# A change to a kernel

A Trainium2 kernel in Tile for eight cores. Each change is traced through the code before it is run; then its result is given, and at the end why.

## The inputs

From the reference program:

~~~python
D_MODEL = 1024
BATCH = 1
SEQ = 256
DEPTH = 2
GRID_W = 64
MLSTM_HEADS = 4
MLSTM_HD = 128
MLSTM_W = MLSTM_HEADS * MLSTM_HD
MLSTM_CHUNK = 64
CONV_W = 5
ATTN_HEADS = 8
KV_HEADS = 2
ATTN_HD = 64
ATTN_W = ATTN_HEADS * ATTN_HD
KV_W = KV_HEADS * ATTN_HD
Q_BLOCK = 128
ROPE_BASE = 10000.0
N_GROUPS = 4
EXPERTS_PER_GROUP = 8
N_EXPERTS = N_GROUPS * EXPERTS_PER_GROUP
TOP_K = 2
EXPERT_HIDDEN = 512
NORM_EPS = 1e-6
SPLIT_SIZES = (MLSTM_W, MLSTM_W, MLSTM_W, MLSTM_W, 4 * MLSTM_HEADS, ATTN_W, KV_W, KV_W, D_MODEL, D_MODEL)
IN_W = sum(SPLIT_SIZES)
kernel_name = 'hybrid_mlstm_gqa_hmoe_encoder'
~~~

The reference program's inputs, by name, type and shape, before any split over the cores:

~~~text
x: bfloat16 [1, 256, 1024]
c: bfloat16 [1, 1024]
w_ada: bfloat16 [2, 1024, 6144]
b_ada: bfloat16 [2, 6144]
norm1_g: bfloat16 [2, 1024]
w_in: bfloat16 [2, 1024, 4880]
b_in: bfloat16 [2, 4880]
conv_w: bfloat16 [2, 5, 1, 1024]
conv_b: bfloat16 [2, 1024]
mlstm_norm_g: bfloat16 [2, 512]
q_norm_g: bfloat16 [2, 64]
k_norm_g: bfloat16 [2, 64]
w_branch_m: bfloat16 [2, 512, 1024]
w_branch_a: bfloat16 [2, 512, 1024]
w_out: bfloat16 [2, 1024, 1024]
norm2_g: bfloat16 [2, 1024]
w_router_group: bfloat16 [2, 1024, 4]
b_router_group: bfloat16 [2, 4]
w_router_expert: bfloat16 [2, 1024, 32]
b_router_expert: bfloat16 [2, 32]
w_gate: bfloat16 [2, 32, 1024, 512]
w_up: bfloat16 [2, 32, 1024, 512]
w_down: bfloat16 [2, 32, 512, 1024]
final_norm_g: bfloat16 [1024]
~~~

## The kernel

This version passes the check below. Parts that the changes do not touch are left out, as marked.

~~~python
import numpy as np
import ml_dtypes
from concourse import mybir
import concourse.bass as bass
BF = mybir.dt.bfloat16
F32 = mybir.dt.float32
I32 = mybir.dt.int32
A = mybir.ActivationFunctionType
O = mybir.AluOpType
X = mybir.AxisListType.X
G8 = [list(range(8))]
AX = ("core_a", "core_b", "hbm")
# ... lines 13 to 23 stand in the diff
    return {
        "x": (None, None, AX),
        "norm1_g": (None, AX),
        "norm2_g": (None, AX),
        "final_norm_g": (AX,),
        "w_branch_m": (None, None, AX),
        "w_branch_a": (None, None, AX),
        "w_out": (None, None, AX),
# ... lines 32 to 46 left out
    S = np.concatenate([-np.sin(angr), np.sin(angr), -np.sin(angc), np.sin(angc)], 1)
# ... lines 48 to 65 left out
def kernel(tc, ins, outs):
    nc = tc.nc
    V, S, P, T = nc.vector, nc.scalar, nc.gpsimd, nc.tensor
    cf_n, cb_n, pf_n, mk_n = _tables()
    cf_d, cb_d, pf_d, mk_d = [nc.inline_tensor(a, name=n) for a, n in ((cf_n, "t_cf"), (cb_n, "t_cb"), (pf_n, "t_pf"), (mk_n, "t_mk"))]
    sp = nc.sync
    pid = sp.partition_id()
# ... lines 73 to 78 left out
    def mm(out, lhsT, rhs, start, stop):
        T.matmul(out, lhsT, rhs, start=start, stop=stop)
    with tc.sbuf_pool(name="sb", bufs=1) as sb, tc.sbuf_pool(name="wk", bufs=1) as wk, \
            tc.sbuf_pool(name="wm", bufs=12) as wmp, tc.psum_pool(name="ps", bufs=8) as psp:
        _n = [0]
        def ps(shape, dtype=F32):
            _n[0] += 1
            return psp.tile(shape, dtype, name="p%d" % _n[0], tag="bank")
        def pt(n, name, r=None):
            f = wt([128, n // 2] if r is None else [128, r, n // 2], F32, name)
            return f, f[:].bitcast(BF)
        def st(shape, dtype, name):
            return sb.tile(shape, dtype, name=name)
        def wt(shape, dtype, name):
            _n[0] += 1
            return wk.tile(shape, dtype, name="%s_%d" % (name, _n[0]), tag=TAG.get(name, name))
# ... lines 95 to 100 left out
        xt = wt([128, 2, 128], BF, "xt")
        rows = st([36, 128], BF, "rows")
        rowl = st([15, 128], BF, "rowl")
        rowb = st([1, 2, NA], BF, "rowb")
# ... lines 105 to 108 left out
        win, wbm, wba, wo, wmt = {}, {}, {}, {}, {}
        ad = S.dma_start
        gd_ = P.dma_start
        mhalf = st([128, 8], F32, "mhalf")
        V.memset(mhalf[:], -0.5)
# ... lines 114 to 120 stand in the diff
        ad(out=xt[:], in_=ins["x"][0].rearrange("(t p) f -> p t f", p=128))
        S.activation(th8[:], mhalf[:], A.Tanh)
        ad(out=rowa[2:3, :], in_=ins["norm1_g"][0:1, :])
        ad(out=rowa[0:2, :], in_=ins["b_ada"].rearrange("l (m d) -> m l d", m=6)[0:2, 0, bass.ds(apid * 128, 128)])
        for m in range(2):
            sp.dma_start(out=wada[:, :, m, :],
                         in_=ins["w_ada"][0, :, bass.ds(pid * 128 + m * 1024, 128)].rearrange("(k p) f -> p k f", p=128))
        sp.dma_start(out=cf[:, 0:256], in_=cf_d[:, 0:256])
        sp.dma_start(out=qkg[:, :, 0:64], in_=ins["q_norm_g"][:, :].unsqueeze(0))
        sp.dma_start(out=qkg[:, :, 64:128], in_=ins["k_norm_g"][:, :].unsqueeze(0))
        gh_, gk_ = gpid // 2, gpid // 4
        d = 0
        for off, n in ((2064 + gpid * 64, 64), (2576 + gk_ * 64, 64), (2704 + gk_ * 64, 64), (2048, 16), (1024 + gh_ * 128, 128)):
            gd_(out=rowb[:, :, d:d + n], in_=bin_[:, bass.ds(off, n)].unsqueeze(0))
            d += n
        for i, off in enumerate((gh_ * 128, 512 + gh_ * 128, 1536 + gh_ * 128, 2832 + gpid * 128, 3856 + gpid * 128)):
            gd_(out=rows[26 + 2 * i:28 + 2 * i, :], in_=bin_[:, bass.ds(off, 128)])
        def conv_loads():
            for i in range(2):
                gd_(out=rows[2 + 12 * i:12 + 12 * i, :], in_=ins["conv_w"][:, :, 0, bass.ds(gh_ * 128 + 512 * i, 128)].rearrange("l j d -> (l j) d"))
                gd_(out=rows[12 + 12 * i:14 + 12 * i, :], in_=ins["conv_b"][:, bass.ds(gh_ * 128 + 512 * i, 128)])
            gd_(out=rows[0:2, :], in_=ins["mlstm_norm_g"][:, bass.ds(gh_ * 128, 128)])
        def load_win(l, a, b):
            d = 0
            hp, kp = pid // 2, pid // 4
            for i, (off, n) in enumerate(((2064 + pid * 64, 64), (2576 + kp * 64, 64), (2704 + kp * 64, 64), (2048, 16),
                           (1024 + hp * 128, 128), (hp * 128, 128), (512 + hp * 128, 128), (1536 + hp * 128, 128),
                           (2832 + pid * 128, 128), (3856 + pid * 128, 128))):
                if a <= i < b:
                    sp.dma_start(out=win[l][:, :, d:d + n],
                                 in_=ins["w_in"][l, :, bass.ds(off, n)].rearrange("(k p) f -> p k f", p=128))
                d += n
        win[0] = wt([128, 8, NW], BF, "win")
        load_win(0, 0, 5)
        conv_loads()
        wad2 = wmp.tile([128, 8, 512], BF, name="wad2", tag="wm")
        wad1 = []
# ... lines 158 to 164 stand in the diff
                        sp.dma_start(out=ws[e][:].rearrange("p (k h) f -> p k h f", h=2)[:, k:k + 2, h, :],
                                     in_=ins["w_down"][l, e].rearrange("(k p) (h f) -> p k h f", p=128, h=2)[:, k:k + 2, h, :])
            for e in range(4):
                wmt[l, 2, e] = ws[e]
# ... lines 169 to 196 stand in the diff
            nm = ("w_gate", "w_up", "w_down")[kind]
# ... lines 198 to 204 stand in the diff
                    src = src.rearrange("(k p) (h f) -> p k h f", p=128, h=2)
                    for k in range(4):
                        sp.dma_start(out=w[:, 2 * k:2 * k + 2, :], in_=src[:, k])
                else:
                    src = src.rearrange("(k p) f -> p k f", p=128)
                    for a, b in ((0, 1), (1, 3), (3, 4), (4, 5), (5, 7), (7, 8)):
                        sp.dma_start(out=w[:, a:b, :], in_=src[:, a:b, :])
                wmt[l, kind, e] = w
# ... lines 213 to 220 left out
        S.activation(th8[:], c8[:, 0:8], A.Tanh, scale=0.5)
# ... lines 222 to 241 left out
        def mods(ws, out, bias):
            mods_ev(*mods_mm(ws), out, bias)
# ... lines 244 to 254 left out
        def allgather(pairs, mid=None):
            with tc.collective(replica_groups=G8, shared_outs=[o[:] for o, _, _ in pairs], sems=len(pairs)) as cc:
                incs = []
                for (o, i, pat), sm in zip(pairs, cc.sems):
                    incs.append(cc.remote_dma_broadcast_einops(o[:], i[:], remote_sem=sm, repeat=pat))
                if mid is not None:
                    mid()
                for (o, i, pat), sm, inc in zip(pairs, cc.sems, incs):
                    cc.wait_inc(sm, inc, acquire=[o[:]])
# ... lines 264 to 268 left out
        def warm(src, n, w=512):
            p = ps([128, 512])
            for i in range(n):
                mm(p[:, 0:w], identb, src[:, 0:w], True, True)
        def weave(chains, known={}):
            free, done, now, ask, live, need, last = {}, dict(known), {}, {}, 0, set(), {}
            for i, g in enumerate(chains):
                now[i], ask[i] = 0.0, next(g, None)
            while any(a is not None for a in ask.values()):
                best = None
                for i, a in ask.items():
                    if a is None:
                        continue
                    if a[0] in ("bank", "free", "set"):
                        best = (-1.0, i, 0.0)
                        break
                    if i in need and live >= 8:
                        continue
                    if any(n not in done for n in a[2:]):
                        continue
                    t = max([now[i] + (0.0 if last.get(i) == a[0] == "T" else LAT.get(last.get(i), 0.0)), free.get(a[0], 0.0)] + [done[n] for n in a[2:]])
                    if best is None or t < best[0] - 0.05:
                        best = (t, i, t)
                _, i, t = best
                a = ask[i]
                if a[0] == "set":
                    done[a[1]] = now[i] + LAT.get(last.get(i), 0.0)
                elif a[0] == "free":
                    live -= 1
                elif a[0] == "bank":
                    need.add(i)
                else:
                    if i in need:
                        need.discard(i)
                        live += 1
                    free[a[0]] = t + a[1]
                    now[i], last[i] = t + a[1], a[0]
                ask[i] = next(chains[i], None)
        colv = st([128, 51], F32, "colv")
        prep = {}
        mall = st([128, 2, 48], F32, "mall")
        sh1 = st([128, 8, 2], BF, "sh1")
        tsum = st([128, 2, 2], F32, "tsum")
        sel = st([36, 2, 10], BF, "sel")
# ... lines 313 to 337 left out
        def consts(l, shv, shc):
            w = win[l]
            pcb = ps([128, 512])
            for k in range(8):
                for h in range(2):
                    mm(pcb[:, 0:NA], shc(k, h).to_broadcast([128, 128]), w[:, k, 0:NA], k == 0 and h == 0, False)
            mm(pcb[:, 0:NA], onesb[0:1, :], rowb[0:1, l, :], False, True)
            return pcb
        def consts_ev(pcb):
            cbc = wt([128, NA], F32, "cbc")
            S.copy(cbc[:], pcb[:, 0:NA])
            return cbc
        def tap_sums():
# ... lines 351 to 373 stand in the diff
            s2 = wt([128, 8, 2], BF, "s2")
            V.tensor_copy(s2[:, :, 0], sh2)
            V.tensor_tensor(s2[:, :, 1], sh2, s2[:, :, 0], O.subtract)
# ... lines 377 to 383 left out
        def pick(l, lo_, hi_):
# ... lines 385 to 388 left out
            V.tensor_reduce(modt[:, l, lo_:hi_], tmp[:], X, O.add)
        def send_x(l, xs, mid=None):
            n = 518 if l == 0 else 516
            pay_, pay = pt(n, "pay0")
# ... lines 393 to 395 left out
            S.activation(sq[:], xs[:], A.Square)
# ... lines 397 to 403 left out
            ev_, ev = pt(n, "ev0", 8)
            allgather([(ev_, pay_, "R p f -> S p R f")], mid and (lambda: mid(pay)))
            dln = wt([128, 1], F32, "dln")
            S.activation(dln[:], pay[:, 0:1], A.Softplus)
            return ev, pay
        def layer(l, xs, ev, pre):
            w = win[l]
            tap = lambda i, j: colv[:, 17 + 12 * i + 5 * l + j:18 + 12 * i + 5 * l + j]
            def projT(j):
                p = ps([128, 256])
                for k in range(8):
                    for h in range(2):
                        mm(p[:], w[:, k, NA + 128 * j:NA + 128 * j + 128], ev[:, k, h * 256:(h + 1) * 256],
# ... lines 417 to 426 stand in the diff
            def c_g(j):
                yield "bank",
                p = ps([128, 256])
                yield from col_steps(p[:], j, lambda k, h: ev[:, k, h * 256:(h + 1) * 256], 256, 4, "qh", "vm", "tho")
                tmp = wt([128, 256], F32, "tg%d" % j)
# ... lines 432 to 438 stand in the diff
            def c_mods():
                yield "bank",
                yield "T", .85, "ct", "xa"
# ... lines 442 to 444 left out
                V.tensor_copy(colv[:, 0:15], pm[:, 256:271])
                mods_ev(pm, n, paym[:, 256:264].bitcast(F32), colv[:, 0:4])
                yield "free",
            def c_rstd():
                ss = wt([128, 2], F32, "ss")
                yield "V", .09
                V.tensor_reduce(ss[:], ev[:, :, 512:516].bitcast(F32).rearrange("p r t -> p t r"), X, O.add)
# ... lines 452 to 457 left out
                st_["rstd"] = rstd
                yield "set", "rstd"
# ... lines 460 to 464 left out
                rbs = wt([128, 256], F32, "rbs")
# ... lines 466 to 485 left out
            def c_tok():
# ... lines 487 to 489 left out
                if l == 0:
# ... lines 491 to 496 left out
                    yield "free",
                else:
                    st_["cbc"] = pre[0]
                    yield "set", "cc"
                yield "set", "cbc"
                for t in range(2):
                    yield "V", .35, "rstd"
                    V.scalar_tensor_tensor(xa[:, t, 0:208], pa[:, t, :], st_["rstd"][:, t:t + 1], st_["cbc"][:, 0:208], O.mult, O.add)
                yield "free",
                yield "set", "xa"
            def c_const():
                if l == 0:
                    yield "bank",
                    yield "T", .2, "cc"
                    pcv = ps([128, 512])
                    mm(pcv[:, 15:51], rows[:], identb[0:36, 0:36], True, True)
                    yield "V", .12, "xa"
                    V.tensor_copy(colv[:, 15:51], pcv[:, 15:51])
                    yield "free",
                    yield "V", .3
                    tap_sums()
# ... lines 518 to 531 stand in the diff
                yield "S", .1, "xa"
                S.activation(sp_[:].unsqueeze(3), gx[:, :, :, 1, bass.ds(ahp, 1)], A.Softplus, scale=-1.0)
                st_["sp"] = sp_
                yield "set", "sp0"
                gi = wt([128, 2, 2], F32, "gi")
                yield "S", .1
                S.copy(gi[:].unsqueeze(3), gx[:, :, :, 0, bass.ds(ahp, 1)])
                yield "bank",
                yield "T", .95
# ... lines 541 to 549 left out
                yield "bank",
                yield "T", 1.2
# ... lines 552 to 595 left out
                V.tensor_tensor(kp[:, 2:258], p[:], st_["rbs"][:], O.mult)
# ... lines 597 to 613 left out
            def c_q():
# ... lines 615 to 619 left out
                V.tensor_tensor(qp[:, bass.ds(4 - vhalf * 4, 132)], p[:], st_["rbs"][:, bass.ds(vhalf * 124, 132)], O.mult)
# ... lines 621 to 631 left out
                S.activation(th[:], acc[:], A.Tanh, scale=0.5)
                yield "V", .2
                V.scalar_tensor_tensor(acc[:], th[:], 1.0, acc[:], O.add, O.mult)
                st_["qh"] = acc
                yield "set", "qh"
            def c_v():
                yield "bank",
                pv_ = ps([128, 2, NA - 208])
                yield from tok_steps(pv_, 208, NA, "xa", "ct")
                for t in range(2):
                    yield "V", .26
                    V.scalar_tensor_tensor(xa[:, t, 208:NA], pv_[:, t, :], st_["rstd"][:, t:t + 1], st_["cbc"][:, 208:NA], O.mult, O.add)
                yield "free",
                yield "set", "vm"
            def c_o():
                yield "bank",
                pmo = ps([128, 128])
                yield from col_steps(pmo[:], 2, lambda k, h: ev[:, k, bass.ds(thalf * 128 + h * 256, 128)], 128, 2, "xa", "ct")
                mo = wt([128, 128], F32, "mo")
                yield "V", .2, "rbs"
# ... lines 652 to 658 stand in the diff
            def c_attn():
                xq = xa[:, :, 0:128]
                sqa = wt([128, 2, 128], F32, "sqa")
                yield "S", .31, "xa"
                S.activation(sqa[:], xq, A.Square)
                ssq = wt([128, 4], F32, "ssq")
                yield "V", .34
                V.tensor_reduce(ssq[:], sqa[:].rearrange("p t (a f) -> p (t a) f", f=64), X, O.add)
# ... lines 667 to 671 left out
                st_["rq"] = rq
                yield "set", "rq"
            def c_prep():
                if l == 0:
                    yield "bank",
                    yield "T", .2
# ... lines 678 to 684 left out
            def c_rope():
# ... lines 686 to 689 left out
                rb = wt([128, 2, 128], F32, "rb")
# ... lines 691 to 696 left out
                ra = wt([128, 2, 128], F32, "ra")
# ... lines 698 to 701 left out
                ro = wt([128, 2, 2, 64], F32, "ro")
# ... lines 703 to 770 left out
            def c_mix():
# ... lines 772 to 789 left out
                At = wt([128, 256], F32, "At")
# ... lines 791 to 820 left out
                yield "free",
# ... lines 822 to 824 left out
                yield "free",
# ... lines 826 to 828 left out
                yield "V", .2, "tho"
                V.scalar_tensor_tensor(hs[:], st_["tho"][:], 1.0, hs[:], O.add, O.mult)
                yield "bank",
                yield "T", .3
# ... lines 833 to 837 left out
                yield "free",
                yield "S", .2
                S.copy(paym[:, 0:128], hn[:])
# ... lines 841 to 846 stand in the diff
                evy = wt([128, 4 * (256 + 264)], F32, "evy")
                eva_ = evy[:, 0:1024].rearrange("p (r f) -> p r f", r=8)
                evm_ = evy[:, 1024:1024 + 4 * ne].rearrange("p (r f) -> p r f", r=8)
# ... lines 850 to 857 stand in the diff
                    mm(pa_[:], wba[l][:, r, :], eva[:, r, :], r == 0, r == 7)
                mg = wt([128, 256], F32, "mg")
                V.scalar_tensor_tensor(mg[:], sg[4][:], 1.0, pa_[:], O.add, O.mult)
                pm_ = ps([128, 2, 128])
                for r in range(4):
                    for h in range(2):
                        mm(pm_[:], wbm[l][:, r, :], evm[:, 2 * r:2 * r + 2, h * 128:(h + 1) * 128],
                           r == 0 and h == 0, r == 3 and h == 1)
                mg2 = wt([128, 256], F32, "mg2")
                V.scalar_tensor_tensor(mg2[:], sg[3][:], 1.0, pm_[:].rearrange("p a b -> p (a b)"), O.add, O.mult)
                V.tensor_tensor(mg[:], mg[:], mg2[:], O.add)
                n2 = 512
                pay2_, pay2 = pt(n2, "pay2")
# ... lines 871 to 877 stand in the diff
                    pick(0, 2, 6)
                    V.scalar_tensor_tensor(G[:, 0, 1:2], modt[:, 0, 4:5], 1.0, colv[:, 12:13], O.add, O.mult)
                crb = router_consts(l)
                gh = wt([128, 1], F32, "gh")
                V.tensor_scalar(gh[:], modt[:, l, 2:3], 0.5, None, O.mult)
                warm(pay2, 16 if l == 0 else 20, 256)
                po = ps([128, 256])
# ... lines 885 to 893 stand in the diff
                V.tensor_scalar(u2[:], xm[:], G[:, l, 1:2], None, O.mult)
                sq = wt([128, 256], F32, "sq")
                S.activation(sq[:], xm[:], A.Square)
# ... lines 897 to 926 stand in the diff
                rsqrt(rs2[:], ms2[:], 2)
                ri2 = wt([128, 2], F32, "ri2")
                V.tensor_tensor(ri2[:], ms2[:], rs2[:], O.mult)
                lg = wt([128, 2, 36], F32, "lg")
                for t in range(2):
                    V.scalar_tensor_tensor(lg[:, t, :], ls[:, t, 0:36], rs2[:, t:t + 1], crb[:], O.mult, O.add)
                gm = wt([128, 2], F32, "gm")
                V.tensor_reduce(gm[:], lg[:, :, 0:4], X, O.max)
# ... lines 935 to 939 left out
                S.activation(ge[:], gd[:], A.Exp)
# ... lines 941 to 962 left out
                cw = wt([128, 2, 4], F32, "cw")
# ... lines 964 to 977 left out
                def count():
# ... lines 979 to 982 left out
                    V.tensor_reduce(cmx[:], pcn[:], X, O.max)
# ... lines 984 to 987 left out
                    V.tensor_reduce(no[:], ov[:], X, O.add)
# ... lines 989 to 993 left out
                ED = F32 if l == 0 else BF
                rsrc = wt([128, 8, 256], ED, "rsrc")
                moeb = wt([128, 2, 2048], BF, "moeb")
                xg = moeb[:, 0].rearrange("p (h k f) -> p h k f", h=2, k=8)
                rw = moeb[:, 1].rearrange("p (h f) -> p h f", h=2)
                te = lambda a: a.rearrange("p t e -> p (t e)").unsqueeze(2).to_broadcast([128, 8, 32])
# ... lines 1000 to 1005 stand in the diff
                    ohri = wt([128, 2, 128], F32, "ohri")
                    V.tensor_tensor(ohri[:], ohb[:], ri2[:].unsqueeze(2).to_broadcast([128, 2, 128]), O.mult)
                    if first:
                        nis.append(count())
# ... lines 1010 to 1018 stand in the diff
                    for t in range(2):
                        mm(prr[:], onesf, ohri[:, t, :], t == 0, t == 1)
                    rrow = wt([128, 128], F32, "rrow")
                    S.copy(rrow[:], prr[:])
# ... lines 1023 to 1025 left out
                    for t in range(2):
                        mm(pw[:, 1:2], ohri[:, t, :], onesf[:, 0:1], t == 0, t == 1)
                    xps = {}
                    for k in range(0, 8, 2):
                        if nh == 1:
                            for k_ in (k, k + 1):
                                V.scalar_tensor_tensor(xg[:, 0, k_, :], rrow[:], sh2[:, k_:k_ + 1], pxg[k_ // 4][:, k_ % 4, :], O.mult, O.add)
# ... lines 1033 to 1035 left out
                        for k_ in (k, k + 1):
                            V.scalar_tensor_tensor(xp[:, k_ % 4, :], rrow[:], sh2[:, k_:k_ + 1], pxg[k_ // 4][:, k_ % 4, :], O.mult, O.add)
                        S.copy(xg[:, 0, k:k + 2, :], xp[:, k % 4:k % 4 + 2, :])
# ... lines 1039 to 1048 left out
                    for kind, pp_ in ((0, pg_), (1, pu_)):
                        for k in range(8):
                            for h in range(nh):
                                for e in range(4):
                                    T.matmul(pp_[32 * e:32 * e + 32, :], xg[:, h, k, 32 * e:32 * e + 32], wmt[l, kind, e][:, k, :],
                                             start=(k == 0 and h == 0), stop=(k == 7 and h == nh - 1), tile_position=(0, 32 * e))
                    if first:
                        weights()
                    ohw = wt([128, 2, 128], F32, "ohw")
# ... lines 1058 to 1065 stand in the diff
                    poT = ps([128, 2, 128], BF)
                    for t in range(2):
                        T.transpose(poT[:, t, :], ohb[:, t, :], identb)
                    for t in range(2):
                        mm(pw[:, 0:1], ohw[:, t, :], onesf[:, 0:1], t == 0, t == 1)
# ... lines 1071 to 1073 left out
                    for hf in range(2):
                        V.tensor_tensor(tha[:, hf * 256:hf * 256 + 256], tha[:, hf * 256:hf * 256 + 256], pu_[:, hf * 256:hf * 256 + 256], O.mult)
                        pat.append(ps([128, 2, 128]))
                        for f in range(2):
                            T.transpose(pat[hf][:, f, :], tha[:, (2 * hf + f) * 128:(2 * hf + f + 1) * 128], identf)
                        S.copy(at[:, 0, 2 * hf:2 * hf + 2], pat[hf][:])
                    if nh == 2:
                        for hf in range(2):
                            V.tensor_tensor(at[:, 1, 2 * hf:2 * hf + 2], pat[hf][:], at[:, 0, 2 * hf:2 * hf + 2], O.subtract)
# ... lines 1083 to 1092 stand in the diff
                            k = q * 2 + kk
                            for h in range(nh):
                                mm(pcb_[:, kk, :], rw[:, h, k * 128:(k + 1) * 128], ohT[:], h == 0, h == nh - 1)
                        if not first:
                            V.tensor_tensor(rsrc[:, 2 * q:2 * q + 2, :], rsrc[:, 2 * q:2 * q + 2, :], pcb_[:], O.add)
                        elif q == 3:
                            V.tensor_copy(rsrc[:, 7, :], pcb_[:, 1])
                            S.copy(rsrc[:, 6, :], pcb_[:, 0])
                        elif q % 2 == 0:
                            S.copy(rsrc[:, 2 * q:2 * q + 2, :], pcb_[:])
                        else:
                            V.tensor_copy(rsrc[:, 2 * q:2 * q + 2, :], pcb_[:])
                    for q in range(4):
                        pd = ps([128, 256])
                        for f in range(4):
                            for h in range(nh):
                                for e in range(4):
                                    T.matmul(pd[32 * e:32 * e + 32, :], at[:, h, f, 32 * e:32 * e + 32],
                                             wmt[l, 2, e][:, 2 * f + q // 2, (q % 2) * 256:(q % 2) * 256 + 256],
                                             start=(f == 0 and h == 0), stop=(f == 3 and h == nh - 1), tile_position=(0, 32 * e))
                        S.activation(rw[:, 0, q * 256:(q + 1) * 256], pd[:], A.Identity, scale=wrow[:])
                        if nh == 2:
                            V.scalar_tensor_tensor(rw[:, 1, q * 256:(q + 1) * 256], pd[:], wrow[:], rw[:, 0, q * 256:(q + 1) * 256],
# ... lines 1116 to 1121 stand in the diff
                nreg = nc.values_load(ni[0:1, 0:1], min_val=0, max_val=8)
                with tc.For_i(0, nreg):
                    V.tensor_scalar(pos[:], pos[:], -32.0, None, O.add)
# ... lines 1125 to 1135 stand in the diff
                pick(1, 0, 6)
                for i in range(2):
                    V.scalar_tensor_tensor(G[:, 1, i:i + 1], modt[:, 1, 3 * i + 1:3 * i + 2], 1.0, colv[:, 11 + 2 * i:12 + 2 * i], O.add, O.mult)
                V.tensor_copy(sh1[:, :, 0], mall[:, 1, 0:8])
                V.tensor_tensor(sh1[:, :, 1], mall[:, 1, 0:8], sh1[:, :, 0], O.subtract)
                nxt = consts(1, None, lambda k, h: sh1[:, k, h:h + 1])
            if l == 1:
                return (rdst, hv, modt[:, l, 5:6], xm), None
            y = wt([128, 256], F32, "y")
            for h in hv:
                V.tensor_reduce(y[:, h], rdst[:, :, h].rearrange("p r f -> p f r"), X, O.add)
# ... lines 1147 to 1149 left out
        def late_loads():
            gd_(out=rowl[0:4, :], in_=ins["b_ada"][0, bass.ds(2048 + gpid * 512, 512)].rearrange("(m d) -> m d", d=128))
            gd_(out=rowl[4:10, :], in_=ins["b_ada"][1, bass.ds(gpid * 768, 768)].rearrange("(m d) -> m d", d=128))
            gd_(out=rowl[10:12, :], in_=ins["norm1_g"][:, :])
            gd_(out=rowl[12:14, :], in_=ins["norm2_g"][:, :])
            gd_(out=rowl[14:15, :], in_=ins["final_norm_g"][:].unsqueeze(0))
            sp.dma_start(out=br[:, :, 0:4], in_=ins["b_router_group"][:, :].unsqueeze(0))
            sp.dma_start(out=br[:, :, 4:36], in_=ins["b_router_expert"][:, :].unsqueeze(0))
            for l in range(2):
                sp.dma_start(out=wr[:, l, :, 0:4], in_=ins["w_router_group"][l].rearrange("(k p) f -> p k f", p=128))
                sp.dma_start(out=wr[:, l, :, 4:36], in_=ins["w_router_expert"][l].rearrange("(k p) f -> p k f", p=128))
            sp.dma_start(out=wrs[:, :, 0:4], in_=ins["w_router_group"][:, bass.ds(pid * 128, 128), :].rearrange("l p f -> p l f"))
            sp.dma_start(out=wrs[:, :, 4:36], in_=ins["w_router_expert"][:, bass.ds(pid * 128, 128), :].rearrange("l p f -> p l f"))
        def after_send(pay):
            gate(win[0][0:1, 0, NA:NA + 1], pay[0:1, 256:257])
            load_win(0, 5, 7)
            sp.dma_start(out=cf[:, 256:], in_=cf_d[:, 256:])
            sp.dma_start(out=mk[:], in_=mk_d[bass.ds(pid, 1), :, :].rearrange("a p f -> (a p) f"))
            sp.dma_start(out=pf[:], in_=pf_d[bass.ds(pid, 1), :, :].rearrange("a p f -> (a p) f"))
            load_win(0, 7, 10)
            load_ada0()
            load_proj(0)
            late_loads()
            warm(pay, 9)
            warm(pay, 4, 256)
        ev, pay = send_x(0, xs, after_send)
        first.__exit__(None, None, None)
# ... lines 1177 to 1183 stand in the diff
        payf_, payf = pt(264, "payf", None)
        evf_ = wt([128, 2, 8, 66], F32, "evf")
        evf = evf_[:].bitcast(BF)
# ... lines 1187 to 1189 left out
        ob = wt([128, 2, 8, 128], BF, "ob")
        with tc.manual_schedule(engines=ORD):
            for t, h in enumerate(hv):
                V.tensor_reduce(y[:, h], rdst[:, :, h].rearrange("p r f -> p f r"), X, O.add)
                V.scalar_tensor_tensor(xn[:, h], y[:, h], g2, xm[:, h], O.mult, O.add)
                S.activation(sq[:, h], xn[:, h], A.Square)
                V.tensor_scalar(xf[:, h], xn[:, h], colv[:, 14:15], None, O.mult)
                mm(pq[:, t:t + 1], sq[:, h], onesf[:, 0:1], True, True)
                T.transpose(pf_t[:, t, :], xf[:, h], identf)
                S.copy(payf[:, t * 132 + 128:t * 132 + 130].bitcast(F32), pq[:, t:t + 1])
                S.copy(payf[:, t * 132:t * 132 + 128], pf_t[:, t])
            sl = [slice(t * 66, t * 66 + 65) for t in range(2)]
            with tc.collective(replica_groups=G8, shared_outs=[evf_[:, t, :, 0:65] for t in range(2)], sems=2) as cc:
                incs = [cc.remote_dma_broadcast_einops(evf_[:, t, :, 0:65], payf_[:, sl[t]], remote_sem=cc.sems[t], repeat="R p f -> S p R f")
                        for t in range(2)]
                for t in range(2):
                    cc.wait_inc(cc.sems[t], incs[t], acquire=[evf_[:, t, :, 0:65]])
# ... lines 1207 to 1215 left out
~~~

## The check

Each version is built for the chip and then run in the instruction-level simulator with its race detector on. The run must end, and the outputs must be finite and agree with the reference within bounds. A version can fail by a data race, a semaphore race, a deadlock, NaN or inf, wrong values, a read of memory that it has not written, or a refusal by the build. The simulator fills memory that was never written with NaN and refuses most reads of bytes that still belong to an earlier tile. Tile gives a tile its slot at its first write; tiles of one tag take their slots in the order in which the code first writes them, while other ready work may be reordered; a deadlock over slots is found when the kernel is built.

## Change 1, to the kernel above

~~~diff
--- before.py
+++ after.py
@@ -13,11 +13,11 @@
 EPS = 1e-6
 CT = .00045
 LAT = {"T": .21, "V": .13, "S": .13, "P": .1}
-ORD = {mybir.EngineType.PE, mybir.EngineType.DVE, mybir.EngineType.Activation, mybir.EngineType.Pool}
+ORD = {mybir.EngineType.PE, mybir.EngineType.DVE, mybir.EngineType.Activation, mybir.EngineType.Pool, mybir.EngineType.SP}
 NA = 336
 NW = NA + 640
 TAG = {a: g.split()[0] for g in (
-    "ev0 ev3 rdst", "evy rsrc ob wad1b", "ev2 evf moeb", "pay0 pay3 payf", "dg th1 uh xt", "sqa ro oh mg2", "ra At ohw", "rb vm ohri",
+    "ev0 ev3 rdst", "evy rsrc ob", "ev2 evf moeb", "pay0 pay3 payf", "dg th1 uh xt", "sqa ro oh mg2", "ra At ohw", "rb vm ohri",
     "paya pay2", "acc1 tg4", "AT u", "mo mg sq", "du PT", "W tha", "Pm at",
     "acc0 ohb", "th0 ohT", "hl0 rrow", "xs0 xs2", "xp0 qkp") for a in g.split()}
 def input_shard_spec():
@@ -114,7 +114,7 @@
         th8 = st([128, 8], F32, "th8")
         wada = wt([128, 8, 2, 128], BF, "wada")
         bin_ = ins["b_in"]
-        first = tc.manual_schedule(engines=ORD | {mybir.EngineType.SP})
+        first = tc.manual_schedule(engines=ORD)
         first.__enter__()
         ad(out=cb[:], in_=cb_d[:, :])
         ad(out=crow[:], in_=ins["c"].rearrange("o (k p) -> (o k) p", p=128))
@@ -158,7 +158,7 @@
         def load_down(l, after):
             ws = [wmp.tile([128, 8, 512], BF, name="wm_%d_2_%d" % (l, e), tag="wm") for e in range(4)]
             if after is not None:
-                gate(ws[0][0:1, 0, 0:1], after)
+                gate(ws[0][0:1, :, 0], after)
             for h in range(2):
                 for e in range(4):
                     for k in range(0, 4, 2):
@@ -169,28 +169,23 @@
         def load_ada0():
             for k in range(0, 8, 2):
                 sp.dma_start(out=wad2[:, k:k + 2, :], in_=ins["w_ada"][0, k * 128:k * 128 + 256, bass.ds(2048 + pid * 512, 512)].rearrange("(k p) f -> p k f", p=128))
-        def load_ada1(part, after=None):
-            if part == 0:
-                wad1.append(wk.tile([128, 8, 256], BF, name="wad1a", tag="wada"))
-            else:
-                wad1.append(wt([128, 8, 512], BF, "wad1b"))
-            if after is not None:
-                gate(wad1[part][0:1, 0, 0:1], after)
-            off, n = ((0, 256), (256, 512))[part]
-            for k in range(0, 8, 2):
-                sp.dma_start(out=wad1[part][:, k:k + 2, :], in_=ins["w_ada"][1, k * 128:k * 128 + 256, bass.ds(pid * 768 + off, n)]
-                             .rearrange("(k p) f -> p k f", p=128))
+        def load_ada1():
+            for part, tag in enumerate(("wada", "wad1", "wp")):
+                t = wk.tile([128, 8, 256], BF, name="wad1%d" % part, tag=tag)
+                for k in range(0, 8, 2):
+                    sp.dma_start(out=t[:, k:k + 2, :], in_=ins["w_ada"][1, k * 128:k * 128 + 256, bass.ds(pid * 768 + 256 * part, 256)]
+                                 .rearrange("(k p) f -> p k f", p=128))
+                wad1.append((t, 2))
         def load_proj(l, after=None):
-            wbm[l] = wt([128, 4, 128], BF, "wbm")
-            wba[l] = wt([128, 8, 128], BF, "wba")
-            wo[l] = wt([128, 8, 128], BF, "wo")
+            wp = wt([128, 20, 128], BF, "wp")
+            wbm[l], wba[l], wo[l] = wp[:, 0:4], wp[:, 4:12], wp[:, 12:20]
             if after is not None:
                 for t_ in (wbm, wba, wo):
-                    gate(t_[l][0:1, 0, 0:1], after)
+                    gate(t_[l][:, 0, 0:8], after)
             for h in range(2):
                 sp.dma_start(out=wba[l][64 * h:64 * h + 64], in_=ins["w_branch_a"][l].rearrange("(k p) f -> p k f", p=64))
-            sp.dma_start(out=wbm[l][:], in_=ins["w_branch_m"][l].rearrange("(k p) f -> p k f", p=128))
-            sp.dma_start(out=wo[l][:], in_=ins["w_out"][l].rearrange("(k p) f -> p k f", p=128))
+            sp.dma_start(out=wbm[l], in_=ins["w_branch_m"][l].rearrange("(k p) f -> p k f", p=128))
+            sp.dma_start(out=wo[l], in_=ins["w_out"][l].rearrange("(k p) f -> p k f", p=128))
         def gate(tile_ap, after):
             V.tensor_copy(tile_ap, after)
         def load_moe(l, kind, es, after=None):
@@ -198,7 +193,7 @@
             for e in es:
                 w = wmp.tile([128, 8, 512], BF, name="wm_%d_%d_%d" % (l, kind, e), tag="wm")
                 if after is not None:
-                    gate(w[0:1, 0, 0:1], after)
+                    gate(w[0:1, :, 0], after)
                     after = None
                 src = ins[nm][l, e]
                 if kind == 2:
@@ -351,23 +346,27 @@
             for l in range(2):
                 for i in range(2):
                     V.tensor_reduce(tsum[:, l, i:i + 1], colv[:, 17 + 12 * i + 5 * l:22 + 12 * i + 5 * l], X, O.add)
-        def consts2(l, shv):
+        def consts2(l, shv, j0, j1):
             w = win[l]
             pst = ps([128, 512])
-            mm(pst[:, 0:10], rows[:], sel[:, l], True, False)
+            mm(pst[:, 2 * j0:2 * j1], rows[:], sel[:, l, 2 * j0:2 * j1], True, False)
             for k in range(8):
-                for j in range(5):
-                    mm(pst[:, 2 * j:2 * j + 2], w[:, k, NA + 128 * j:NA + 128 * j + 128], shv(k), False, k == 7 and j == 4)
+                for j in range(j0, j1):
+                    mm(pst[:, 2 * j:2 * j + 2], w[:, k, NA + 128 * j:NA + 128 * j + 128], shv(k), False, k == 7 and j == j1 - 1)
             return pst
-        def consts2_ev(l, pst):
-            ct = wt([128, 5], F32, "ct")
-            V.tensor_reduce(ct[:], pst[:, 0:10].rearrange("p (n two) -> p n two", two=2), X, O.add)
+        def consts2_ev(l, pst, j0, j1):
+            ct = wt([128, 5], F32, "ct%d" % j0)
+            V.tensor_reduce(ct[:, j0:j1], pst[:, 2 * j0:2 * j1].rearrange("p (n two) -> p n two", two=2), X, O.add)
+            return ct
+        def conv_bias(l, ct):
             cvb = wt([128, 2], F32, "cvb")
             for i in range(2):
                 S.activation(cvb[:, i:i + 1], ct[:, i:i + 1], A.Identity, scale=tsum[:, l, i:i + 1], bias=colv[:, 27 + 12 * i + l:28 + 12 * i + l])
+            return cvb
+        def half_const(ct):
             cth = wt([128, 5], F32, "cth")
-            S.activation(cth[:], ct[:], A.Copy, scale=0.5)
-            return ct, cth, cvb
+            S.activation(cth[:, 2:5], ct[:, 2:5], A.Copy, scale=0.5)
+            return cth
         def router_consts(l):
             pr = ps([128, 36])
             sh2 = mall[:, l, 24:32]
@@ -417,10 +416,6 @@
                            k == 0 and h == 0, k == 7 and h == 1)
                 return p
             st_ = {}
-            load_moe(l, 0, range(4), after=ev[0:1, 0, 0:1])
-            if l == 1:
-                load_moe(l, 1, range(1))
-                load_proj(1, ev[0:1, 0, 0:1])
             xa = wt([128, 2, NA], F32, "xa")
             paym_, paym = pt(264, "paym")
             sg = {}
@@ -432,7 +427,7 @@
                 yield "V", .34, "rbs"
                 V.tensor_tensor(tmp[:], p[:], st_["rbs"][:], O.mult)
                 yield "free",
-                yield "S", .4, "sp"
+                yield "S", .4, "sp", "cth"
                 S.activation(tmp[:], tmp[:], A.Tanh, scale=0.5, bias=st_["cth"][:, j:j + 1])
                 sg[j] = tmp
                 yield "set", "g%d" % j
@@ -518,14 +513,25 @@
                 if l == 0:
                     yield "bank",
                     yield "T", 1.25, "cc"
-                    pst = consts2(0, lambda k: ev[:, k, 516:518])
+                    pst = consts2(0, lambda k: ev[:, k, 516:518], 0, 5)
                     yield "V", .07
-                    st_["ct"], st_["cth"], st_["cvb"] = consts2_ev(0, pst)
-                    yield "S", .66
+                    st_["ct"] = ct = consts2_ev(0, pst, 0, 5)
                     yield "free",
+                    yield "S", .56
+                    st_["cvb"] = conv_bias(0, ct)
+                    yield "set", "ct"
                 else:
-                    st_["ct"], st_["cth"], st_["cvb"] = pre[1]
-                yield "set", "ct"
+                    st_["ct"], st_["cvb"] = pre[1:]
+                    yield "set", "ct"
+                    yield "bank",
+                    yield "T", .75, "xa"
+                    pst = consts2(1, lambda k: sh1[:, k, :], 2, 5)
+                    yield "V", .07
+                    ct = consts2_ev(1, pst, 2, 5)
+                    yield "free",
+                yield "S", .1
+                st_["cth"] = half_const(ct)
+                yield "set", "cth"
             def c_decay():
                 gx = xa[:, :, 192:208].rearrange("p t (d two h) -> p t d two h", d=2, two=2)
                 sp_ = wt([128, 2, 2], F32, "sp_")
@@ -652,7 +658,7 @@
                 V.tensor_tensor(mo[:], pmo[:], st_["rbs"][:, bass.ds(vhalf * 128, 128)], O.mult)
                 yield "free",
                 tho = wt([128, 128], F32, "tho")
-                yield "S", .29, "sp"
+                yield "S", .29, "sp", "cth"
                 S.activation(tho[:], mo[:], A.Tanh, scale=0.5, bias=st_["cth"][:, 2:3])
                 st_["tho"] = tho
                 yield "set", "tho"
@@ -841,6 +847,13 @@
                 yield "V", .2
                 V.tensor_tensor(paym[:, 128:256], hn[:], paym[:, 0:128], O.subtract)
             with tc.manual_schedule(engines=ORD):
+                if l == 0:
+                    load_moe(0, 0, range(3), after=ev[0:1, 0, 0:8])
+                else:
+                    gate(win[1][0:1, 0, NA + 256:NW:128], ev[0:1, 0, 0:3])
+                    load_win(1, 7, 10)
+                    load_proj(1, ev[:, 0, 0:8])
+                    load_moe(1, 0, range(4), after=ev[0:1, 0, 0:8])
                 weave([c_rstd(), c_prep(), c_mix(), c_decay(), c_tok(), c_table(), c_const(), c_k(), c_q(), c_attn(), c_rope(), c_v(), c_o(), c_va()] + ([c_mods()] if l == 0 else []) + [c_g(4)])
                 paya_ = st_["paya"]
                 ne = 264 if l == 0 else 256
@@ -850,8 +863,11 @@
                 eva, evm = eva_.bitcast(BF), evm_.bitcast(BF)
                 allgather([(eva_, paya_, "R p f -> S p R f"), (evm_, paym_[:, 0:ne // 2], "R p f -> S p R f")])
                 if l == 0:
+                    load_moe(0, 0, (3,), after=evm[0:1, 0, 0:8])
                     prepare(1)
-                weave([c_g(3)], {"qh": 0, "vm": 0, "tho": 0, "rbs": 0, "sp": 0})
+                else:
+                    load_moe(1, 1, (0,), after=evm[0:1, 0, 0:8])
+                weave([c_g(3)], {"qh": 0, "vm": 0, "tho": 0, "rbs": 0, "sp": 0, "cth": 0})
                 warm(w[:, 0], 4, 256)
                 pa_ = ps([128, 256])
                 for r in range(8):
@@ -871,7 +887,7 @@
                 split(pay2[:, 0:256], pay2[:, 256:512], mg[:])
                 ev2_, ev2 = pt(n2, "ev2", 8)
                 allgather([(ev2_, pay2_, "R p f -> S p R f")])
-                load_moe(l, 1, range(1) if l == 0 else (1, 2), after=evm[0:1, 0, 0:1])
+                load_moe(l, 1, (0, 1) if l == 0 else (1, 2), after=ev2[0:1, 0, 0:8])
                 warm(pay2, 12, 256)
                 if l == 0:
                     V.tensor_copy(mall[:, 0, 16:48].rearrange("p (r f) -> p r f", r=8), evm[:, :, 256:264].bitcast(F32))
@@ -885,9 +901,6 @@
                 for k in range(8):
                     for h in range(2):
                         mm(po[:], wo[l][:, k, :], ev2[:, k, h * 256:(h + 1) * 256], k == 0 and h == 0, k == 7 and h == 1)
-                if l == 0:
-                    load_ada1(0, ev2[0:1, 0, 0:1])
-                    load_ada1(1, ev2[0:1, 0, 0:1])
                 xm = wt([128, 256], F32, "xm")
                 V.scalar_tensor_tensor(xm[:], po[:], gh[:], xs[:], O.mult, O.add)
                 u2 = wt([128, 256], F32, "u")
@@ -897,30 +910,30 @@
                 uh = wt([128, 2, 256], BF, "uh")
                 split(uh[:, 0], uh[:, 1], u2[:])
                 plg = ps([128, 2, 37])
-                pt3 = ps([128, 2, 2, 128], BF)
+                n3 = 2 - l
+                pt3 = ps([128, 2, n3, 128], BF)
                 for t in range(2):
                     mm(plg[:, t, 36:37], sq[:, t * 128:(t + 1) * 128], onesf[:, 0:1], True, True)
-                for h in range(2):
+                for h in range(n3):
                     for t in range(2):
                         T.transpose(pt3[:, t, h, :], uh[:, h, t * 128:(t + 1) * 128], identb)
                 for t in range(2):
                     for h in range(2):
                         mm(plg[:, t, 0:36], uh[:, h, t * 128:(t + 1) * 128], wrs[:, l, :], h == 0, h == 1)
-                pay3_, pay3 = pt(660, "pay3")
-                V.tensor_copy(pay3[:, 0:512], pt3[:].rearrange("p t h f -> p (t h f)"))
-                S.copy(pay3[:, 512:660].bitcast(F32), plg[:].rearrange("p t f -> p (t f)"))
-                ev3_, ev3 = pt(660, "ev3", 8)
+                b3 = 256 * n3
+                pay3_, pay3 = pt(b3 + 148, "pay3")
+                V.tensor_copy(pay3[:, 0:b3], pt3[:].rearrange("p t h f -> p (t h f)"))
+                S.copy(pay3[:, b3:].bitcast(F32), plg[:].rearrange("p t f -> p (t f)"))
+                ev3_, ev3 = pt(b3 + 148, "ev3", 8)
                 allgather([(ev3_, pay3_, "R p f -> S p R f")])
-            warm(ev3[:, 0], 9)
-            if l == 1:
-                load_moe(1, 1, (3,), after=ev3[0:1, 0, 0:1])
-                load_down(1, ev3[0:1, 0, 0:1])
-            if l == 0:
-                load_moe(0, 1, (1, 2, 3), after=ev3[0:1, 0, 0:1])
-                load_down(0, None)
+            warm(ev3[:, 0], 9 * (l + 1), b3)
             with tc.manual_schedule(engines=ORD):
+                load_moe(l, 1, (2, 3) if l == 0 else (3,), after=ev3[0:1, 0, 0:8])
+                load_down(l, ev3[0:1, 0, 0:8])
+                if l == 0:
+                    load_ada1()
                 ls = wt([128, 2, 37], F32, "ls")
-                V.tensor_reduce(ls[:].rearrange("p t f -> p (t f)"), ev3[:, :, 512:660].bitcast(F32).rearrange("p r f -> p f r"), X, O.add)
+                V.tensor_reduce(ls[:].rearrange("p t f -> p (t f)"), ev3[:, :, b3:].bitcast(F32).rearrange("p r f -> p f r"), X, O.add)
                 ms2 = wt([128, 2], F32, "ms2")
                 V.tensor_scalar(ms2[:], ls[:, :, 36], 1.0 / 1024, EPS, O.mult, O.add)
                 rs2 = wt([128, 2], F32, "rs2")
@@ -1000,6 +1013,7 @@
                 flat = lambda a: a.rearrange("p t (e j) -> p (t e) j", j=32)
                 evw_ = wt([128, 8, 6], F32, "evw")
                 nis = []
+                paym2_ = wt([128, 6], F32, "paym2")
                 def expert_pass(first):
                     ohb = wt([128, 2, 128], BF, "ohb")
                     V.tensor_tensor(flat(ohb[:]), iota.unsqueeze(1).to_broadcast([128, 8, 32]), te(pos[:]), O.is_equal)
@@ -1010,9 +1024,9 @@
                     pxg = [ps([128, 4, 128]) for _ in range(2)]
                     def gather(k):
                         for t in range(2):
-                            for h in range(2):
-                                mm(pxg[k // 4][:, k % 4, :], ev3[:, k, t * 256 + h * 128:t * 256 + h * 128 + 128], ohb[:, t, :],
-                                   t == 0 and h == 0, t == 1 and h == 1)
+                            for h in range(n3):
+                                mm(pxg[k // 4][:, k % 4, :], ev3[:, k, (t * n3 + h) * 128:(t * n3 + h) * 128 + 128], ohb[:, t, :],
+                                   t == 0 and h == 0, t == 1 and h == n3 - 1)
                     for k in range(4):
                         gather(k)
                     prr = ps([128, 128])
@@ -1058,8 +1072,8 @@
                     V.tensor_tensor(flat(ohw[:]), flat(ohb[:]), te(cw[:]), O.mult)
                     if first and l == 0:
                         win[1] = wt([128, 8, NW], BF, "win")
-                        gate(win[1][0:1, 0, 0:1], cw[0:1, 0, 0:1])
-                        load_win(1, 0, 10)
+                        gate(win[1][0:1, 0, 0:320:64], cw[0:1].rearrange("p t e -> p (t e)")[:, 0:5])
+                        load_win(1, 0, 5)
                     tha = wt([128, 512], F32, "tha")
                     S.activation(tha[:], pg_[:], A.Tanh, scale=rr[:])
                     V.scalar_tensor_tensor(tha[:], tha[:], 1.0, pg_[:], O.add, O.mult)
@@ -1083,10 +1097,6 @@
                     wrow = wt([128, 1], F32, "wrow")
                     V.tensor_copy(wrow[:], pw[:, 0:1])
                     S.copy(ohT[:], poT[:].rearrange("p t f -> p (t f)"))
-                    if first and l == 0:
-                        paym2_ = wt([128, 6], F32, "paym2")
-                        mods([(wad1[0], 2), (wad1[1], 4)], paym2_[:], colv[:, 4:10])
-                        allgather([(evw_, paym2_, "R p f -> S p R f")])
                     def combine(q):
                         pcb_ = ps([128, 2, 256])
                         for kk in range(2):
@@ -1116,6 +1126,8 @@
                                                    O.mult, O.subtract)
                         if q > 0:
                             combine(q - 1)
+                        if first and l == 0 and q == 3:
+                            mods(wad1, paym2_[:], colv[:, 4:10])
                     combine(3)
                 expert_pass(True)
                 ni = nis[0]
@@ -1125,11 +1137,18 @@
                     expert_pass(False)
             rdst = wt([128, 8, 256], ED, "rdst")
             hv = [slice(0, 128), slice(128, 256)]
-            with tc.collective(replica_groups=G8, shared_outs=[rdst[:, :, h] for h in hv], sems=2) as cc:
+            with tc.collective(replica_groups=G8, shared_outs=[rdst[:, :, h] for h in hv] + [evw_[:]] * (1 - l), sems=3 - l) as cc:
                 incs = [cc.remote_dma_broadcast_einops(rdst[:, :, h], rsrc[:, :, h], remote_sem=sm, rearrange="R p S f -> S p R f")
                         for h, sm in zip(hv, cc.sems)]
+                if l == 0:
+                    incw = cc.remote_dma_broadcast_einops(evw_[:], paym2_[:], remote_sem=cc.sems[2], repeat="R p f -> S p R f")
                 for h, sm, inc in zip(hv, cc.sems, incs):
                     cc.wait_inc(sm, inc, acquire=[rdst[:, :, h]])
+                if l == 0:
+                    cc.wait_inc(cc.sems[2], incw, acquire=[evw_[:]])
+            if l == 0:
+                gate(win[1][0:1, 0, NA:NA + 256:128], rdst[0:1, 0, 0:2])
+                load_win(1, 5, 7)
             nxt = None
             if l == 0:
                 V.tensor_copy(mall[:, 1, :].rearrange("p (r f) -> p r f", r=8), evw_[:])
@@ -1177,7 +1196,8 @@
         xs, pre = layer(0, xs, ev, None)
         with tc.manual_schedule(engines=ORD):
             ev, pay = send_x(1, xs)
-            pre = (consts_ev(pre), consts2_ev(1, consts2(1, lambda k: sh1[:, k, :])))
+            ct = consts2_ev(1, consts2(1, lambda k: sh1[:, k, :], 0, 2), 0, 2)
+            pre = (consts_ev(pre), ct, conv_bias(1, ct))
             warm(pay, 12, 256)
         xs, _ = layer(1, xs, ev, pre)
         rdst, hv, g2, xm = xs
~~~

### Trace

**Step 1. The hunks in order.**
- ORD gains SP. TAG drops `wad1b` from the `evy` group.
- `first` uses ORD.
- `load_down` and `load_moe` gates widen to eight elements.
- `load_ada1` becomes three [128,8,256] tiles on tags `wada`, `wad1` and `wp`.
- `load_proj` packs three tiles into one `wp`, and its gates span 128 partitions.
- `consts2` takes a column range. `consts2_ev` splits into three functions, with tags `ct0` and `ct2`.
- `layer`: the early loads move into the manual schedule, and `cth` becomes a weave name.
- `c_const` uses a bank in layer 1.
- `pt3`, `pay3` and `ev3` shrink through `n3` and `b3`.
- The `win[1]` load is split 0-5, 5-7, 7-10.
- `mods(wad1)` moves to q==3, and `evw_` joins the `rdst` collective.
- `pre` becomes a triple.

**Step 2. `wm` slots.** Does any load wait for a slot freed only behind it? The pool has 12. The first tile is `wad2`. Layer 0 then writes gate weights 0,1,2 (tiles 2-4), 3 (tile 5), up 0,1 (6-7), up 2,3 (8-9) and down 0-3 (10-13). Tile 13 needs the slot of `wad2`; `c_mods`, which comes last in the layer 0 weave list before `c_g(4)`, is woven ahead of `load_down`. The exact `wad2` read sits in omitted lines. Layer 1 writes 4+1+2+1+4 = 12 tiles, 14-25, over tiles 2-13, whose readers end with layer 0's `For_i`. Every expert appears once: `range(3)` and `(3,)`, `(0, 1)` and `(2, 3)`; then `(0,)`, `(1, 2)` and `(3,)`. No cycle arises.

**Step 3. SP in program order.** Does an SP DMA sit ahead of something its own gate needs? In layer 0 the queue is: gate weights after `ev`; one more after `evm`; up weights after `ev2`; the rest after `ev3`. Each gate is emitted after the allgather it reads, and each load after its gate. `load_ada1` has no gate but waits for slots only. If a collective issues on SP, the loads ahead of it depend on earlier work alone. In layer 1 `load_win(1, 7, 10)`, `load_proj(1, …)` and the gate weights all wait on `ev`, which is already gathered. The order is consistent.

**Step 4. Tags `wada`, `wad1`, `wp`.** The order of first writes on `wp` is `wp` of layer 0 (in `after_send`), `wad12`, then `wp` of layer 1. The first is last read by `mm(po[:], wo[l][:, k, :], …)`, ahead of `load_ada1()`. The second is read by `mods(wad1, …)` in layer 0's first expert pass. The third starts with a gate in layer 1. `wada` goes from the early modulation weights to `wad10`. Sizes: `wp` is 20·128·2 = 5120 bytes, the same as 1024+2048+2048 before; `wad1` adds 4096 bytes. Dropping `wad1b` frees nothing, since `evy` needs 8320. The full SBUF total cannot be formed, as many tiles are in omitted lines; growth is about 4 KiB.

**Step 5. `mods` with three pairs.** `wad1.append((t, 2))` three times gives six columns, matching `paym2_` [128,6] and `colv[:, 4:10]`. Part `p` starts at `pid * 768 + 256 * part`, so the parts cover 0-767 in the old order. The body of `mods_mm` is left out; it already took a list of (tile, count). Its bank comes after `combine(2)`, and the `pd` of q==3 already has its reads by S and V emitted, so the in-order PE meets no bank whose reader lies behind it.

**Step 6. Gate shapes.** `w[0:1, :, 0]` is [1,8] against `ev[0:1, 0, 0:8]`. `win[1][0:1, 0, 0:320:64]` names 0,64,128,192,256, five elements, against five of `cw`. The blocks begin at 0,64,128,192,208, so each holds one; 256 lies in 208-335. `NA:NA + 256:128` gives two against `rdst[0:1, 0, 0:2]`. `NA + 256:NW:128` gives three against `ev[0:1, 0, 0:3]`. For `load_proj`, [128,8] meets [128,8], and both 64-partition halves of `wba` are now gated. All are VectorE copies in SBUF with element-aligned addresses, and a bf16 cast from fp32 is allowed.

**Step 7. `win[1]` reads against loads.** `consts(1, …)` reads columns 0 to NA, loaded by `load_win(1, 0, 5)`. `consts2(1, …, 0, 2)` reads NA to NA+256, loaded by `load_win(1, 5, 7)` after the collective. Columns from NA+256 are first read in layer 1, after `load_win(1, 7, 10)`. Every column has a writer ahead of its reader.

**Step 8. `consts2` in halves.** For j0=2, j1=5, the opening matmul writes `pst[:, 4:10]` with start; the accumulating ones hit 4:6, 6:8 and 8:10 at k=0, at k=4 and lastly at k=7, j=4 with stop. The Trainium skill's PSUM page says a later matmul without the first flag adds where the bit is set; the opener sets exactly those columns. The reduce reads 4:10 only, into `ct[:, 2:5]`.

Does anything read an unwritten column? `half_const` reads 2:5 of the local `ct`, which is `ct2` in layer 1 and the full `ct0` in layer 0. `conv_bias` reads columns 0 and 1. The printed readers of `cth` use columns 2, 3 and 4. `st_["ct"]` in layer 1 holds 0:2 only; its other users, if any, are in omitted lines.

**Step 9. Weave.** Can `best` stay None? The layer 1 `c_const` takes a bank at its `"T", .75, "xa"` step, holds it through one V step, then frees. `c_tok` sets `xa` without needing `cth`. `c_g` and `c_o` wait for `cth` after their `free`, so they hold no bank there. `c_g(3)` gets `"cth": 0` in its known names. The chains always have a step to take on the printed lines.

**Step 10. Smaller `ev3`.** For l=1: n3=1, b3=256, payload 404 columns, statistics at 256:404, which is 74 fp32 = 2·37. The flattened `p t h f` layout matches `(t * n3 + h) * 128` in `gather`; l=0 gives 0,128,256,384 as before. Start is at t=0,h=0 and stop at t=1,h=n3-1. `warm` reads 256 columns, all received. Numerically, layer 1 loses the low half of `u` for the experts; `xg` is a bf16 tile anyway, and the router logits still use both halves of `uh`. The added error is one bf16 rounding.

**Step 11. Three-output collective.** In layer 0, `sems=3 - l` is 3 and the shared outputs are two `rdst` halves and `evw_[:]`. The `zip` over `hv` takes semaphores 0 and 1; `incw` uses `cc.sems[2]`, waited on with its own count, before `mall[:, 1, :]` is filled from `evw_`. `paym2_` is written in the first pass, before the send. In layer 1 neither tile is touched, so neither takes a slot. Each semaphore has one producer and one wait.

**Step 12. `pre`.** `pre = (consts_ev(pre), ct, conv_bias(1, ct))`; layer 1 uses `pre[0]` and unpacks `pre[1:]` into two. `ct0` and `cvb` of layer 0 have had their printed readers by then. The names match.

**Step 13. Weighing.** No fault follows from the printed lines. The likeliest trouble, in order, is the 4 KiB growth, an unseen reader of `st_["ct"]`, and the coarser layer 1 expert input. The riskiest new access is `wad12` over `wp`, closed by the `po` matmuls preceding `load_ada1()` and by the layer 1 gate following `mods(wad1, …)`. The forecast is a pass.

Verdict before the run: it passes the check (chance of passing: 77 in 100).

### Result

The version passed the check.

## Why change 1 passed

A near version produced NaN or inf:

~~~text
concourse.bass_interp.WorkerFailure: Worker process crashed during simulation: 1 (exit code 1), 2 (exit code 1), 3 (exit code 1), 4 (exit code 1), 5 (exit code 1), 6 (exit code 1), 7 (exit code 1), 8 (exit code 1)
Worker 1 raised bass_rust.NonfiniteError: ev3_326_2612 has 40 nan elements, 0.07735148514851485%
(The other workers' errors are in this exception's `raised`, and on stderr.)
~~~

From that version to this one (the hunks that bear on the fault; 8 others are left out):

~~~diff
--- before.py
+++ after.py
@@ -927,5 +927,5 @@
                 ev3_, ev3 = pt(b3 + 148, "ev3", 8)
                 allgather([(ev3_, pay3_, "R p f -> S p R f")])
-            warm(ev3[:, 0], 9, min(512, b3 + 148))
+            warm(ev3[:, 0], 9 * (l + 1), b3)
             with tc.manual_schedule(engines=ORD):
                 load_moe(l, 1, (2, 3) if l == 0 else (3,), after=ev3[0:1, 0, 0:8])
~~~

The tightest place is the payload's layout. In layer 1, `n3 = 2 - l` makes `b3` 256, and each received row of `ev3` is 256 bf16 values followed by 148 columns that hold 74 fp32 statistics. `warm(ev3[:, 0], 9 * (l + 1), b3)` stops at `b3`, so its throwaway matmuls read only real bf16 data. The older width of 512 was safe because the row then had 512 bf16 columns before the statistics. In layer 0 it still has.

The near version wrote `warm(ev3[:, 0], 9, min(512, b3 + 148))`, which is 404 columns in layer 1. The message's 40 NaN are 0.07735 % of 51712 = 128 × 404, exactly that operand. The low half of an fp32 word, read as bf16, is NaN when its exponent bits are all ones and its mantissa bits are not all zero: about 1 in 256, if the low bits are spread evenly, of 128 × 74 = 9472 halves, some 37.

The message names `ev3_326_2612` and no instruction, but the moving operand of the matmuls in `warm` is the only read of `ev3` in the printed lines that has 128 × 404 elements. That this nonfinite operand stops the run comes from the message; the layout comes from the code. The result of `warm` is never read in the printed lines, so harm on a chip is not shown (not run).

The trace in hindsight. Step 10 decided it, but thinly: "`warm` reads 256 columns, all received" has the right number for layer 1. The real risk was not missing bytes but fp32 statistics read as bf16, and step 10 never asked that. Step 13 therefore ranks `wad12` over `wp` as riskiest and omits the `warm` width.

Step 11 is false at "Each semaphore has one producer and one wait": a `repeat=` or `rearrange=` push has all 8 cores adding 2 each, 16 in all (32 for a Shared destination).

Steps 2, 5 and 8 leaned on left-out lines: the `wad2` read, the body of `mods_mm`, other users of `st_["ct"]`. The pass settles for the checker the 4 KiB growth, the `st_["ct"]` doubt and the layer 1 precision.

To carry over. When a packed payload with bf16 columns followed by fp32 words is resized, recompute the width of every read that takes the row as bf16, warm-up matmuls included, and check that it ends at or before the type boundary.
